# A change to a kernel

A Trainium2 kernel in Tile for eight cores. Each change is traced through the code before it is run; then its result is given, and at the end why.

## The inputs

From the reference program:

~~~python
D_MODEL = 1024
BATCH = 1
SEQ = 512
DEPTH = 2
DIFF_HEADS = 4
DIFF_DH = 64
DIFF_DV = 2 * DIFF_DH
DIFF_QK = DIFF_HEADS * 2 * DIFF_DH
DIFF_WIDTH = DIFF_HEADS * DIFF_DV
ROPE_THETA = 500000.0
ROPE_DIMS = DIFF_DH // 4
Q_BLOCK = 128
CONV_CH = D_MODEL - DIFF_WIDTH
CONV_WIDTH = 3
RET_HEADS = 4
RET_DK = D_MODEL // RET_HEADS
RET_DV = 2 * RET_DK
RET_QK = RET_HEADS * RET_DK
RET_VW = RET_HEADS * RET_DV
RET_CHUNK = 128
RET_ROPE_THETA = 10000.0
D_FF = ((8 * D_MODEL // 3 + 127) // 128) * 128
EVEN_IN = 2 * DIFF_QK + DIFF_WIDTH + 3 * CONV_CH
ODD_IN = 2 * RET_QK + 2 * RET_VW
N_EVEN = (DEPTH + 1) // 2
N_ODD = DEPTH // 2
DEEPNORM_ALPHA = (2.0 * DEPTH) ** 0.25
DEEPNORM_BETA = (8.0 * DEPTH) ** -0.25
LN_EPS = 1e-5
NEG_INF = -1e30
kernel_name = "hybrid_diffattn_shortconv_retention_macaron"
~~~

The reference program's inputs, by name, type and shape, before any split over the cores:

~~~text
x: bfloat16 [1, 512, 1024]
ln_g: bfloat16 [2, 3, 1024]
ln_b: bfloat16 [2, 3, 1024]
ffn_w_in: bfloat16 [2, 2, 1024, 5632]
ffn_w_out: bfloat16 [2, 2, 2816, 1024]
even_w_in: bfloat16 [1, 1024, 3072]
even_w_out: bfloat16 [1, 1024, 1024]
diff_lambda: bfloat16 [1, 4, 64]
diff_norm_g: bfloat16 [1, 128]
conv_w: bfloat16 [1, 3, 512]
odd_w_in: bfloat16 [1, 1024, 6144]
odd_w_out: bfloat16 [1, 2048, 1024]
ret_norm_g: bfloat16 [1, 2048]
~~~

## The kernel

This version passes the check below.

~~~python
import math
import numpy as np
import ml_dtypes
import concourse.bass as bass
from concourse import mybir
F32 = mybir.dt.float32
I32 = mybir.dt.int32
BF = mybir.dt.bfloat16
O = mybir.AluOpType
A = mybir.ActivationFunctionType
X = mybir.AxisListType.X
G = [list(range(8))]
S = 4
FF = 352
ALPHA = 4.0 ** 0.25
EPS = 1e-5
LAMBDA_INIT = 0.8 - 0.6 * math.exp(-0.3 * 0)
SLOT = 1040
def input_shard_spec():
    return {"ffn_w_out": (None, None, ("core_a", "core_b", "hbm"), None)}
def _tables():
    bf = ml_dtypes.bfloat16
    t = {}
    t["ident"] = np.eye(128, dtype=np.float32).astype(bf)
    q = np.arange(128)
    t["tri"] = np.where(q[None, :] <= q[:, None], 0.0, -1e30).astype(bf)
    sel = (np.arange(128)[:, None] % 16 == np.arange(16)[None, :]).astype(np.float32)
    t["sel"] = np.concatenate([sel, 0.5 * sel], 1).astype(bf)
    t["ones"] = np.concatenate([np.full((128, 128), 1.0 / 1024), np.ones((128, 1))], 1).astype(bf)
    r, tt = np.arange(128) // 16, np.arange(128) % 16
    t["pair"] = ((r[:, None] // 2 == r[None, :] // 2) & (tt[:, None] == tt[None, :])).astype(np.float32).__truediv__(512).astype(bf)
    perm = np.zeros((128, 128), np.float32)
    pos = np.arange(512, dtype=np.float32)
    inv = np.exp(np.float32(-math.log(500000.0)) * np.arange(8, dtype=np.float32) * np.float32(2.0 / 16))
    ang = (pos[:, None] * inv[None, :].astype(np.float32)).astype(np.float64)
    ce, se = np.ones((128, 512)), np.zeros((128, 512))
    for b in (0, 64):
        for i in range(8):
            perm[b + 8 + i, b + i] = -1.0
            perm[b + i, b + 8 + i] = 1.0
            for o in (0, 8):
                ce[b + o + i] = np.cos(ang[:, i])
                se[b + o + i] = np.sin(ang[:, i])
    t["perm"] = perm.astype(bf)
    t["ecs"] = np.concatenate([ce, se], 1).astype(np.float32)
    inv = np.exp(np.float32(-math.log(10000.0)) * np.arange(128, dtype=np.float32) * np.float32(2.0 / 256))
    ang = (pos[None, :] * inv[:, None].astype(np.float32)).astype(np.float64)
    t["ocs"] = np.concatenate([np.cos(ang), np.sin(ang)], 1).astype(np.float32)
    d = np.arange(512)[None, :] - np.arange(128)[:, None]
    dec = []
    for h in range(4):
        lg = math.log1p(-2.0 ** (-5.0 - h))
        dec.append(np.where(d >= 0, np.exp(lg * np.maximum(d, 0)), 0.0) / 16.0)
    t["decay"] = np.concatenate(dec, 0).astype(np.float32)
    return t
def kernel(tc, ins, outs):
    nc = tc.nc
    out = outs[0]
    dram = {k: nc.inline_tensor(v, name=f"tab_{k}") for k, v in _tables().items()}
    pid = nc.sync.partition_id()
    pv = nc.vector.partition_id()
    hd = pid // 2
    half = pid % 2
    oth = nc.s_assert_within(pid + 1 - 2 * half, 0, 7)
    with tc.sbuf_pool(name="const", bufs=1) as cst, \
         tc.sbuf_pool(name="weights", bufs=1) as wp, \
         tc.sbuf_pool(name="state", bufs=1) as stp, \
         tc.sbuf_pool(name="work", bufs=1) as wk, \
         tc.psum_pool(name="ps", bufs=1) as ps:
        class Op:
            pass
        class Buf:
            def __init__(self, pool):
                self.pool, self.left, self.tile = pool, 0, None
            def ap(self, dt=F32):
                return self.tile[:] if dt == F32 else self.tile[:].bitcast(dt)
        ops, lastw, readers, ph = [], {}, {}, [0]
        def op(eng, dur, fn, r=(), w=(), top=False, tab=None, paced=0, pre=0, post=0):
            o = Op()
            o.eng, o.dur, o.fn, o.top, o.tab, o.paced, o.pre, o.post = eng, dur, fn, top, tab, paced, pre, post
            o.idx, o.phase, o.deps, o.bufs = len(ops), ph[0], set(), []
            for k in r:
                if k in lastw:
                    o.deps.add(lastw[k])
                readers.setdefault(k, []).append(o)
            for k in w:
                if k in lastw:
                    o.deps.add(lastw[k])
                o.deps.update(q for q in readers.get(k, ()) if q is not o)
                readers[k] = []
                lastw[k] = o
            for k in {*r, *w}:
                if isinstance(k, Buf):
                    k.left += 1
                    o.bufs.append(k)
            ops.append(o)
            return o
        PE, ACT, DVE, POOL, DMA = "PE", "ACT", "DVE", "POOL", "DMA"
        col = 0.5133
        def tD(n):
            return 70 + 1.04 * n
        def tA(n):
            return 85 + 0.77 * n
        def tP(n):
            return 100 + 2.05 * n
        def P():
            return Buf("psum")
        def W():
            return Buf("work")
        last_mm = [None]
        def mm(o, l, r, start, stop):
            last_mm[0] = nc.tensor.matmul(o, l, r, start=start, stop=stop)
        ident = cst.tile([128, 128], BF, name="ident")
        ysend = [stp.tile([128, SLOT], BF, name=f"ysend{s}") for s in range(S)]
        xT = [stp.tile([128, 8, 8, 16], BF, name=f"xT{s}") for s in range(S)]
        xa = [stp.tile([128, 8, 16], F32, name=f"xa{s}") for s in range(S)]
        slots = [stp.tile([128, SLOT], BF, name=f"slots{s}") for s in range(S)]
        xo = [stp.tile([128, 8, 16], BF, name=f"xo{s}") for s in range(S)]
        win = [wp.tile([128, 8, 2, 384], BF, name=f"win{f}") for f in range(3)]
        wout = [wp.tile([128, 3, 1024], BF, name=f"wout{f}") for f in range(3)]
        win.append(win[0])
        wout.append(wout[0])
        const_t = {}
        for name, shape, dt in (("sel", [128, 32], BF), ("ones", [128, 129], BF), ("ecs", [128, 1024], F32),
                                ("perm", [128, 128], BF), ("tri", [128, 128], BF), ("ocs", [128, 1024], F32),
                                ("pair", [128, 128], BF)):
            const_t[name] = cst.tile(shape, dt, name=f"c_{name}")
        sel, ones, ecs, perm, tri, ocs, pair = (const_t[n] for n in ("sel", "ones", "ecs", "perm", "tri", "ocs", "pair"))
        lnraw = cst.tile([48, 2, 128], BF, name="lnraw")
        wE = wp.tile([128, 8, 640], BF, name="wE")
        wEo = wp.tile([128, 1024], BF, name="wEo")
        cw = cst.tile([128, 3], BF, name="cw")
        gv = cst.tile([128, 1], BF, name="gv")
        lamr = cst.tile([1, 4, 64], BF, name="lamr")
        wO = wp.tile([128, 8, 1024], BF, name="wO")
        wOv = wp.tile([128, 8, 256], BF, name="wOv")
        wOo = wp.tile([128, 2, 1024], BF, name="wOo")
        decay = cst.tile([128, 512], F32, name="decay")
        ng = cst.tile([128, 2], BF, name="ng")
        neglam = cst.tile([128, 1], F32, name="neglam")
        gvs = cst.tile([128, 1], F32, name="gvs")
        cwf = cst.tile([128, 3], F32, name="cwf")
        ngf = cst.tile([128, 2], F32, name="ngf")
        lng = cst.tile([128, 2, 6, 8], F32, name="lng")
        lab = cst.tile([128, 6, 8], F32, name="lab")
        mhalf = cst.tile([128, 16], F32, name="mhalf")
        kE = stp.tile([128, 512], BF, name="kE")
        vE = stp.tile([128, S, 128], BF, name="vE")
        uE = stp.tile([128, 514], F32, name="uE")
        kO = stp.tile([128, 2, 512], BF, name="kO")
        vO = stp.tile([128, S, 256], BF, name="vO")
        def per_stream(name, shape, dt):
            return [wk.tile(shape, dt, name=f"{name}{s}") for s in range(S)]
        hT = per_stream("hT", [128, 3, 128], BF)
        zz = per_stream("zz", [128, 8, 2, 16], BF)
        z = per_stream("z", [128, 8, 16], F32)
        t1 = per_stream("t1", [128, 8, 16], F32)
        t2 = per_stream("t2", [128, 8, 16], F32)
        msq = per_stream("msq", [128, 16], F32)
        var = per_stream("var", [128, 16], F32)
        rstd = per_stream("rstd", [128, 16], F32)
        qr = per_stream("qr", [128, 2, 128], BF)
        cat = per_stream("cat", [128, 128], BF)
        dg = per_stream("dg", [128, 2, 128], BF)
        an = per_stream("an", [128, 64], BF)
        sq = per_stream("sq", [128, 2, 128], BF)
        sels = per_stream("sels", [128, 16], BF)
        small = per_stream("small", [128, 8], F32)
        nc.gpsimd.memset(mhalf[:], -0.5)
        for f in range(3):
            nc.gpsimd.memset(win[f][:, :, :, FF:384], 0.0)
        nc.gpsimd.memset(wE[:, :, 384:448], 0.0)
        nc.gpsimd.memset(uE[64:128, 0:2], 0.0)
        for s in range(S):
            nc.gpsimd.memset(ysend[s][:, 1024:SLOT], 0.0)
        anchors = []
        def dma(o, i, at=None):
            d = nc.sync.dma_start(out=o, in_=i)
            if at is not None:
                m = None
                while anchors and anchors[0][0] <= at:
                    m = anchors.pop(0)
                if m is not None:
                    anchors.insert(0, m)
                    tc.add_manual_dep(d.ins, m[1].ins.name,
                                      mybir.DependencyInfo(mybir.DependencyClass.Sync, mybir.DependencyReason.DATA),
                                      reason="spread the loads")
        loads = []
        def load(nbytes, o, i, key, paced=True, slow=1, after=()):
            loads.append((nbytes, o, i, key, paced, slow, after))
        sent = [0]
        def rec_loads():
            ph[0] = -1
            for nbytes, o, i, key, paced, slow, after in loads:
                if paced:
                    sent[0] += nbytes
                op(DMA, slow * nbytes / 334.0 + 30, lambda at, o=o, i=i: dma(o, i, at), r=after, w=key,
                   paced=sent[0] if paced else 0)
        def load_win(f, c0, c1, paced=True, after=()):
            l, j = divmod(f, 2)
            for u in range(2):
                src = ins["ffn_w_in"][l, j, c0 * 128:c1 * 128, bass.ds(pid * FF + u * 2816, FF)]
                load((c1 - c0) * 128 * FF * 2, win[f][:, c0:c1, u, 0:FF], src.rearrange("(c p) f -> p c f", p=128),
                     [("win", f % 3, c // 2, u) for c in range(c0, c1, 2)], paced, 1, after)
        def load_wout(f, paced=True):
            l, j = divmod(f, 2)
            src = ins["ffn_w_out"][l, j]
            load(1 << 19, wout[f][:, 0:2, :], src[0:256, :].rearrange("(m p) f -> p m f", p=128), [("wout", f % 3, 0)], paced)
            load(96 * 2048, wout[f][0:96, 2, :], src[256:352, :], [("wout", f % 3, 1)], paced)
        def load_x(s):
            load(1 << 18, ysend[s][:, 0:1024], ins["x"][0, s * 128:(s + 1) * 128, :], [("ys", s, 0), ("ys", s, 1)], False)
        def const(name, paced=True):
            load(const_t[name].shape[1] * 128 * (4 if name in ("ecs", "ocs") else 2), const_t[name][:], dram[name][:], [name], paced)
        load_x(0)
        load(1 << 15, ident[:], dram["ident"][:], ["ident"], False)
        for c in range(0, 8, 2):
            load_win(0, c, c + 2, False)
            if c == 0:
                load_x(1)
        load_wout(0, False)
        load_x(2)
        load_x(3)
        const("sel", False), const("ones", False)
        for i, nm in ((0, "ln_g"), (1, "ln_b")):
            load(12288, lnraw[:, i, :], ins[nm].rearrange("d l (c p) -> (d l c) p", p=128), [("lnraw", i)], False)
        ew = ins["even_w_in"][0].rearrange("(c p) f -> p c f", p=128)
        for o, src in ((0, hd * 128), (128, hd * 128 + 512), (256, pid * 64 + 2560), (320, pid * 64 + 2048),
                       (448, pid * 64 + 1536), (512, pid * 64 + 1024), (576, oth * 64 + 1024)):
            w = 128 if o < 256 else 64
            load(1024 * w * 2, wE[:, :, o:o + w], ew[:, :, bass.ds(src, w)], [("wE", o)], True, 2)
        const("perm"), const("tri")
        small_dma = nc.allow_non_contiguous_dma(reason="small per-channel vectors")
        load(1 << 13, cw[64:128, :], ins["conv_w"][0, :, bass.ds(pid * 64, 64)].rearrange("k p -> p k"), ["cw"])
        load(1 << 13, gv[0:64, :], ins["diff_norm_g"][:, bass.ds(half * 64, 64)].rearrange("o p -> p o"), ["gv"])
        load(1 << 13, lamr[:], ins["diff_lambda"][:], ["lamr"])
        load(1 << 18, ecs[:, 0:512], dram["ecs"][:, 0:512], [("ecs", 0)])
        load(1 << 18, ecs[:, 512:1024], dram["ecs"][:, 512:1024], [("ecs", 1)])
        load(1 << 17, wEo[0:64, :], ins["even_w_out"][0, bass.ds(pid * 64, 64), :], [("wEo", 0)])
        load(1 << 17, wEo[64:128, :], ins["even_w_out"][0, bass.ds(pid * 64 + 512, 64), :], [("wEo", 1)])
        for c in range(0, 8, 2):
            load_win(1, c, c + 2)
        load_wout(1)
        ow = ins["odd_w_in"][0].rearrange("(c p) f -> p c f", p=128)
        hs = (slice(0, 4), slice(4, 8))
        for h in hs:
            load(1 << 18, wO[:, h, 768:1024], ow[:, h, bass.ds(pid * 256 + 2048, 256)], [("wO", 3, h.start)])
            load(1 << 18, wOv[:, h, :], ow[:, h, bass.ds(oth * 256 + 2048, 256)], [("wOv", h.start)])
        for c in range(0, 8, 2):
            load_win(2, c, c + 2)
        load_wout(2)
        for o, src in ((0, hd * 256), (256, hd * 256 + 1024), (512, pid * 256 + 4096)):
            for h in hs:
                load(1 << 18, wO[:, h, o:o + 256], ow[:, h, bass.ds(src, 256)], [("wO", o // 256, h.start)])
        const("ocs"), const("pair")
        load(1 << 18, decay[:], dram["decay"][bass.ds(hd * 128, 128), :], ["decay"])
        load(1 << 13, ng[:], ins["ret_norm_g"][:, bass.ds(pid * 256, 256)].rearrange("o (j p) -> p (o j)", p=128), ["ng"])
        load(1 << 19, wOo[:], ins["odd_w_out"][0, bass.ds(pid * 256, 256), :].rearrange("(j p) f -> p j f", p=128), ["wOo"])
        def prep_ln():
            tp = P()
            def tr():
                for i in range(2):
                    nc.tensor.transpose(tp.ap(BF)[:, i * 48:(i + 1) * 48], lnraw[:, i, :], ident[0:48, 0:48])
            op(PE, 96 * col, tr, [("lnraw", 0), ("lnraw", 1), "ident"], [tp])
            op(DVE, tD(96), lambda: nc.vector.tensor_copy(lng[:].rearrange("p i k c -> p (i k c)"), tp.ap(BF)[:, 0:96]), [tp], ["lng"])
            op(DVE, tD(48), lambda: nc.vector.tensor_scalar(lab[:], lng[:, 1], ALPHA, None, O.mult), ["lng"], ["lab"])
        def prep_even():
            lp = cst.tile([1, 2, 64], F32, name="lp")
            ls = cst.tile([1, 2], F32, name="ls")
            l1 = cst.tile([1, 1], F32, name="l1")
            on1 = cst.tile([1, 128], F32, name="on1")
            lb = P()
            lv = lamr[:].rearrange("o (a b) f -> o a b f", b=2)
            nc.gpsimd.memset(on1[:], 1.0)
            op(DVE, tD(128), lambda: nc.vector.tensor_tensor(lp[:], lv[:, :, 0, :], lv[:, :, 1, :], O.mult), ["lamr"], ["lp"])
            op(DVE, tD(128), lambda: nc.vector.reduce_sum(ls[:], lp[:], axis=X), ["lp"], ["ls"])
            op(ACT, tA(2), lambda: nc.scalar.activation(ls[:], ls[:], A.Exp), ["ls"], ["ls"], tab="exp")
            def comb():
                nc.vector.tensor_tensor(l1[:], ls[:, 1:2], ls[:, 0:1], O.subtract)
                nc.vector.tensor_scalar(l1[:], l1[:], -LAMBDA_INIT, None, O.add)
            op(DVE, 350, comb, ["ls"], ["l1"])
            op(PE, 300, lambda: nc.tensor.matmul(lb.ap()[:, 0:1], on1[:], l1[:], start=True, stop=True), ["l1"], [lb])
            op(DVE, tD(1), lambda: nc.vector.tensor_copy(neglam[:], lb.ap()[:, 0:1]), [lb], ["neglam"])
            op(DVE, tD(1), lambda: nc.vector.tensor_scalar(gvs[0:64, :], gv[0:64, :], 1.0 - LAMBDA_INIT, None, O.mult), ["gv"], ["gvs"])
            op(DVE, tD(1), lambda: nc.vector.tensor_copy(cwf[64:128, :], cw[64:128, :]), ["cw"], ["cwf"])
            op(DVE, tD(512), lambda: nc.vector.tensor_scalar(wE[:, :, 0:128], wE[:, :, 0:128], 0.125, None, O.mult), [], [("wE", 0)])
        def prep_odd():
            op(DVE, tD(2), lambda: nc.vector.tensor_copy(ngf[:], ng[:]), ["ng"], ["ngf"])
            sm = cst.tile([128, 2, 8], F32, name="wvsum")
            mean = cst.tile([128, 8], F32, name="wvmean")
            for h in hs:
                op(DVE, tD(1024), lambda h=h: nc.vector.reduce_sum(sm[:, 0, h], wO[:, h, 768:1024], axis=X), [("wO", 3, h.start)], [("sm", 0, h.start)])
                op(DVE, tD(1024), lambda h=h: nc.vector.reduce_sum(sm[:, 1, h], wOv[:, h, :], axis=X), [("wOv", h.start)], [("sm", 1, h.start)])
            def comb():
                nc.vector.tensor_tensor(mean[:], sm[:, 0, :], sm[:, 1, :], O.add)
                nc.vector.tensor_scalar(mean[:], mean[:], -1.0 / 512, None, O.mult)
            op(DVE, 350, comb, [("sm", a, h.start) for a in range(2) for h in hs], ["wvmean"])
            for c in range(8):
                op(ACT, tA(256), lambda c=c: nc.scalar.activation(wO[:, c, 768:1024], wO[:, c, 768:1024], A.Identity, bias=mean[:, c:c + 1]),
                   ["wvmean"], [("wO", 3, c // 4 * 4)])
        def xk(s):
            return [("xT", s)]
        def packed(s):
            xc = W()
            op(POOL, 1400, lambda: nc.gpsimd.tensor_copy(xc.ap(BF).rearrange("p (c r t) -> p c r t", c=8, r=8), xT[s][:].rearrange("p r c t -> p c r t")),
               xk(s), [xc])
            return xc
        def out_proj(s, ks, lhs, rhs, lkeys, rkeys):
            for n in range(2):
                y = P()
                def f(y=y, n=n):
                    for i, k in enumerate(ks):
                        mm(y.ap(), lhs(k), rhs(k, n), i == 0, i == len(ks) - 1)
                op(PE, 512 * len(ks) * col, f, [*lkeys, *rkeys], [y])
                op(ACT, tA(512), lambda y=y, n=n: nc.scalar.copy(ysend[s][:, n * 512:(n + 1) * 512], y.ap()), [y], [("ys", s, n)])
        def ffn(f, s, c_outer=False):
            ph[0] += 1
            g, u, sg = P(), P(), W()
            gu = (g, u)
            def chain(i, m, cs, first, final):
                for c in cs:
                    mm(gu[i].ap()[:, m * 128:(m + 1) * 128], win[f][:, c, i, m * 128:(m + 1) * 128], xT[s][:, :, c, :],
                       first and c == cs[0], final and c == cs[-1])
            def silu():
                nc.scalar.activation(sg.ap()[:, 0:384], g.ap()[:, 0:384], A.Silu)
            if c_outer:
                for c in range(0, 8, 2):
                    def two(c=c):
                        for cc in (c, c + 1):
                            for i in range(2):
                                for m in range(3):
                                    chain(i, m, (cc,), cc == 0 and m == 0, cc == 7 and m == 2)
                    op(PE, 12 * 128 * col, two, [*xk(s), *(("win", f % 3, c // 2, i) for i in range(2))], [g, u])
                op(ACT, tA(384), silu, [g], [sg], tab="silu")
            else:
                for i in range(2):
                    for m in range(3):
                        op(PE, 8 * 128 * col, lambda i=i, m=m: chain(i, m, range(8), True, True),
                           [*xk(s), *(("win", f % 3, c, i) for c in range(4))], [gu[i]])
                    if i == 0:
                        op(ACT, tA(384), silu, [g], [sg], tab="silu")
            for a, b in ((0, 2), (2, 3)):
                op(DVE, tD(128 * (b - a)), lambda a=a, b=b: nc.vector.tensor_tensor(
                    hT[s][:, a:b, :].rearrange("p m t -> p (m t)"), u.ap()[:, a * 128:b * 128], sg.ap()[:, a * 128:b * 128], O.mult),
                   [u, sg], [("hT", s, a)])
            kp = (128, 128, 96)
            out_proj(s, (0, 1, 2), lambda m: hT[s][0:kp[m], m, :], lambda m, n: wout[f][0:kp[m], m, n * 512:(n + 1) * 512],
                     [("hT", s, 0), ("hT", s, 2)], [("wout", f % 3, 0), ("wout", f % 3, 1)])
        def power(s, y, v, n, keyr, keyw):
            op(POOL, 560, lambda: nc.gpsimd.tensor_tensor(y, v, mhalf[:, 0:n], O.pow), [keyr], [keyw], top=True)
        def exchange(k, s, scale_half, odd=False, last=False):
            w = SLOT if odd else 1024
            def a2a():
                with tc.collective(replica_groups=G, shared_outs=[slots[s][:]], sems=1, stream=f"a{s}") as cc:
                    inc = cc.remote_dma_broadcast_einops(slots[s][:, 0:w], ysend[s][:, 0:w], remote_sem=cc.sems[0],
                                                         rearrange="R (S t) f -> S (R t) f")
                    cc.wait_inc(cc.sems[0], inc, acquire=[slots[s][:]])
            op(DMA, 728, a2a, [("ys", s, 0), ("ys", s, 1)] + ([("ys", s, 2)] if odd else []), [("slots", s)], top=True, pre=600, post=350)
            sl = sel[:, 16:32] if scale_half else sel[:, 0:16]
            slk = ["sel"]
            if odd:
                pp = P()
                def pairs():
                    for b in range(2):
                        mm(pp.ap()[:, 0:1], pair[:], slots[s][:, 1024 + b:1025 + b], b == 0, b == 1)
                op(PE, 30, pairs, ["pair", ("slots", s)], [pp], top=True)
                sv = small[s]
                op(DVE, tD(1), lambda: nc.vector.tensor_scalar(sv[:, 0:1], pp.ap()[:, 0:1], EPS, None, O.add), [pp], [("sv0", s)])
                power(s, sv[:, 1:2], sv[:, 0:1], 1, ("sv0", s), ("sv1", s))
                op(DVE, tD(16), lambda sl=sl: nc.vector.tensor_scalar(sels[s][:], sl, sv[:, 1:2], None, O.mult), [("sv1", s), "sel"], [("sels", s)])
                sl, slk = sels[s][:], [("sels", s)]
            zp, st = P(), P()
            def zsum():
                for c in range(8):
                    mm(zp.ap()[:, c * 16:(c + 1) * 16], slots[s][:, c * 128:(c + 1) * 128], sl, True, True)
            op(PE, 70, zsum, [("slots", s), *slk], [zp], top=True)
            bc = [128, 8, 16]
            op(DVE, tD(128), lambda: nc.vector.tensor_tensor(z[s][:], zp.ap()[:, 0:128].rearrange("p (c t) -> p c t", c=8), xa[s][:], O.add),
               [zp, ("xa", s)], [("z", s)])
            op(ACT, tA(128), lambda: nc.scalar.activation(zz[s][:, :, 1, :], z[s][:], A.Square), [("z", s)], [("zz1", s)])
            op(POOL, tP(64), lambda: nc.gpsimd.tensor_copy(zz[s][:, :, 0, :], z[s][:]), [("z", s)], [("zz0", s)])
            def stats():
                for c in range(8):
                    mm(st.ap()[:, 0:32], ones[:, 0:128], zz[s][:, c, :, :].rearrange("p a t -> p (a t)"), c == 0, c == 7)
            op(PE, 135, stats, [("zz0", s), ("zz1", s), "ones"], [st], top=True)
            op(ACT, tA(16), lambda: nc.scalar.activation(msq[s][:], st.ap()[:, 0:16], A.Square), [st], [("msq", s)])
            op(DVE, tD(16), lambda: nc.vector.tensor_tensor(var[s][:], st.ap()[:, 16:32], msq[s][:], O.subtract), [st, ("msq", s)], [("var", s)])
            op(DVE, tD(16), lambda: nc.vector.tensor_scalar(var[s][:], var[s][:], 0.0, EPS, O.max, O.add), [("var", s)], [("var", s)])
            power(s, rstd[s][:], var[s][:], 16, ("var", s), ("rstd", s))
            op(DVE, tD(128), lambda: nc.vector.tensor_tensor(t1[s][:], z[s][:], st.ap()[:, 0:16].unsqueeze(1).to_broadcast(bc), O.subtract),
               [("z", s), st], [("t1", s)])
            op(DVE, tD(128), lambda: nc.vector.tensor_tensor(t1[s][:], t1[s][:], lng[:, 0, k, :].unsqueeze(2).to_broadcast(bc), O.mult),
               [("t1", s), "lng"], [("t1", s)])
            op(DVE, tD(128), lambda: nc.vector.tensor_tensor(t2[s][:], t1[s][:], rstd[s][:].unsqueeze(1).to_broadcast(bc), O.mult),
               [("t1", s), ("rstd", s)], [("t2", s)])
            op(DVE, tD(128), lambda: nc.vector.tensor_tensor(xo[s][:], t2[s][:], lng[:, 1, k, :].unsqueeze(2).to_broadcast(bc), O.add),
               [("t2", s), "lng"], [("xo", s)])
            if not last:
                def ag():
                    with tc.collective(replica_groups=G, shared_outs=[xT[s][:]], sems=1, stream=f"g{s}") as cc:
                        inc = cc.remote_dma_broadcast_einops(xT[s][:].rearrange("p r c t -> p r (c t)"),
                                                             xo[s][:].rearrange("p c t -> p (c t)"),
                                                             remote_sem=cc.sems[0], repeat="R p f -> S p R f")
                        cc.wait_inc(cc.sems[0], inc, acquire=[xT[s][:]])
                op(DMA, 728, ag, [("xo", s)], [("xT", s)], top=True, pre=600, post=350)
                def resid():
                    nc.vector.scalar_tensor_tensor(xa[s][:], t2[s][:], ALPHA, lab[:, k, :].unsqueeze(2).to_broadcast(bc), O.mult, O.add)
                op(DVE, tD(128), resid, [("t2", s), "lab"], [("xa", s)])
                return
            tp = P()
            def tr():
                for c in range(8):
                    nc.tensor.transpose(tp.ap(BF)[0:16, c * 128:(c + 1) * 128], xo[s][:, c, :], ident[:])
            op(PE, 1024 * col, tr, [("xo", s), "ident"], [tp], top=True)
            rows = W()
            rk = [rows]
            op(ACT, tA(512), lambda: nc.scalar.copy(rows.ap(BF)[0:16, 0:512], tp.ap(BF)[0:16, 0:512]), [tp], rk)
            op(DVE, tD(512), lambda: nc.vector.tensor_copy(rows.ap(BF)[0:16, 512:1024], tp.ap(BF)[0:16, 512:1024]), [tp, rows], [("rows2", s)])
            fin = slots[s]
            def ag_out():
                with tc.collective(replica_groups=G, shared_outs=[fin[:]], sems=1, stream=f"g{s}") as cc:
                    inc = cc.remote_dma_broadcast_einops(fin[:, 0:1024], rows.ap(BF)[0:16, :], remote_sem=cc.sems[0], repeat="R t f -> S (R t) f")
                    cc.wait_inc(cc.sems[0], inc, acquire=[fin[:]])
                nc.sync.dma_start(out=out[0, s * 128:(s + 1) * 128, :], in_=fin[:, 0:1024])
            op(DMA, 1500, ag_out, [rows, ("rows2", s)], [("slots", s)], top=True, pre=600, post=2500)
        def even(s):
            ph[0] += 1
            t0 = s * 128
            nk = t0 + 128
            pr, vp, qkb = P(), P(), W()
            xc = packed(s)
            weo = (0, 128, 256, 384)
            def proj(m):
                for c in range(8):
                    mm(pr.ap()[:, m * 128:(m + 1) * 128], wE[:, c, m * 128:(m + 1) * 128], xT[s][:, :, c, :], c == 0, c == 7)
            wkey = ([("wE", 0)], [("wE", 128)], [("wE", 256), ("wE", 320)], [("wE", 448)])
            for m in range(4):
                op(PE, 1024 * col, lambda m=m: proj(m), [*xk(s), *wkey[m]], [pr])
                if m == 1:
                    op(ACT, tA(256), lambda: nc.scalar.copy(qkb.ap(BF)[:, 0:256], pr.ap()[:, 0:256]), [pr], [qkb])
            def pv_():
                for c in range(8):
                    mm(vp.ap()[:, 0:128], xc.ap(BF)[:, c * 128:(c + 1) * 128], wE[:, c, 512:640], c == 0, c == 7)
            op(PE, 1024 * col, pv_, [xc, ("wE", 512), ("wE", 576)], [vp])
            op(PE, 256 * col, lambda: mm(vp.ap()[:, 128:384], perm[:], qkb.ap(BF)[:, 0:256], True, True), [qkb, "perm"], [vp])
            op(ACT, tA(128), lambda: nc.scalar.copy(vE[:, s, :], vp.ap()[:, 0:128]), [vp], [("vE", s)])
            bc = [128, 2, 128]
            r1, r2 = W(), W()
            def v3(t, a, n):
                return t[:, a:a + n * 128].rearrange("p (b t) -> p b t", b=n)
            op(DVE, tD(256), lambda: nc.vector.tensor_tensor(v3(r1.ap(), 0, 2), v3(pr.ap(), 0, 2), ecs[:, t0:nk].unsqueeze(1).to_broadcast(bc), O.mult),
               [pr, ("ecs", 0)], [r1])
            op(DVE, tD(256), lambda: nc.vector.tensor_tensor(v3(r2.ap(), 0, 2), v3(vp.ap(), 128, 2), ecs[:, 512 + t0:512 + nk].unsqueeze(1).to_broadcast(bc), O.mult),
               [vp, ("ecs", 1)], [r2])
            op(DVE, tD(128), lambda: nc.vector.tensor_tensor(qr[s][:, 0, :], r1.ap()[:, 0:128], r2.ap()[:, 0:128], O.add), [r1, r2], [("qr", s)])
            op(DVE, tD(128), lambda: nc.vector.tensor_tensor(kE[:, t0:nk], r1.ap()[:, 128:256], r2.ap()[:, 128:256], O.add), [r1, r2], [("kE", s)])
            cx, cy, ct = W(), W(), W()
            hi = slice(64, 128)
            op(ACT, tA(128), lambda: nc.scalar.copy(cx.ap()[hi, 0:128], pr.ap()[0:64, 256:384]), [pr], [cx])
            op(DVE, tD(128), lambda: nc.vector.tensor_tensor(uE[hi, 2 + t0:2 + nk], pr.ap()[hi, 256:384], cx.ap()[hi, 0:128], O.mult), [pr, cx], [("uE", s)])
            uk = [("uE", s)] + ([("uE", s - 1)] if s else []) + ["cwf"]
            def conv():
                y, t = cy.ap()[hi, 0:128], ct.ap()[hi, 0:128]
                nc.gpsimd.tensor_scalar(y, uE[hi, t0:nk], cwf[hi, 0:1], None, O.mult)
                for i in (1, 2):
                    nc.gpsimd.tensor_scalar(t, uE[hi, t0 + i:nk + i], cwf[hi, i:i + 1], None, O.mult)
                    nc.gpsimd.tensor_tensor(y, y, t, O.add)
            op(POOL, 1700, conv, uk, [cy, ct])
            op(DVE, tD(128), lambda: nc.vector.tensor_tensor(cat[s][hi, :], pr.ap()[hi, 384:512], cy.ap()[hi, 0:128], O.mult), [pr, cy], [("cat1", s)])
            pb = W()
            sm = small[s]
            for b in range(2):
                rows = slice(b * 64, b * 64 + 64)
                sc = P()
                def score(sc=sc, rows=rows):
                    mm(sc.ap()[:, 0:nk], qr[s][rows, 0, :], kE[rows, 0:nk], True, False)
                    mm(sc.ap()[:, t0:nk], ident[:], tri[:], False, True)
                op(PE, (nk + 128) * col, score, [("qr", s), *(("kE", i) for i in range(s + 1)), "ident", "tri"], [sc], top=True)
                op(DVE, tD(nk), lambda b=b, sc=sc: nc.vector.reduce_max(sm[:, b:b + 1], sc.ap()[:, 0:nk], axis=X, negate=True), [sc], [("mx", s, b)])
                op(ACT, tA(nk), lambda b=b, sc=sc: nc.scalar.activation(pb.ap(BF)[:, b * 512:b * 512 + nk], sc.ap()[:, 0:nk], A.Exp, bias=sm[:, b:b + 1], accum_out=sm[:, 2 + b:3 + b]),
                   [sc, ("mx", s, b)], [pb, ("ssum", s, b)], tab="exp")
            op(DVE, tD(2), lambda: nc.vector.reciprocal(sm[:, 4:6], sm[:, 2:4]), [("ssum", s, 0), ("ssum", s, 1)], [("rec", s)])
            op(DVE, tD(64), lambda: nc.vector.tensor_scalar(dg[s][:, 0, :], ident[:], sm[:, 4:5], None, O.mult), [("rec", s), "ident"], [("dg", s, 0)])
            op(DVE, tD(64), lambda: nc.vector.tensor_scalar(dg[s][:, 1, :], ident[:], sm[:, 5:6], neglam[:], O.mult, O.mult), [("rec", s), "ident", "neglam"], [("dg", s, 1)])
            at, av, ats = P(), P(), W()
            def combine():
                for kb in range(s + 1):
                    for b in range(2):
                        mm(at.ap()[:, kb * 128:(kb + 1) * 128], pb.ap(BF)[:, b * 512 + kb * 128:b * 512 + (kb + 1) * 128], dg[s][:, b, :], b == 0, b == 1)
            op(PE, 2 * nk * col, combine, [pb, ("dg", s, 0), ("dg", s, 1)], [at], top=True)
            op(ACT, tA(nk), lambda: nc.scalar.copy(ats.ap(BF)[:, 0:nk], at.ap()[:, 0:nk]), [at], [ats])
            def pvm():
                for kb in range(s + 1):
                    mm(av.ap()[:, 0:128], ats.ap(BF)[:, kb * 128:(kb + 1) * 128], vE[:, kb, :], kb == 0, kb == s)
            op(PE, nk * col, pvm, [ats, *(("vE", i) for i in range(s + 1))], [av], top=True)
            op(ACT, tA(128), lambda: nc.scalar.activation(sq[s][:, 0, :], av.ap()[:, 0:128], A.Square, accum_out=sm[:, 6:7]), [av], [("sq", s), ("ss", s)])
            op(DVE, tD(1), lambda: nc.vector.tensor_scalar(sm[:, 6:7], sm[:, 6:7], 1.0 / 128, EPS, O.mult, O.add), [("ss", s)], [("ss", s)])
            power(s, sm[:, 7:8], sm[:, 6:7], 1, ("ss", s), ("rs", s))
            op(DVE, tD(64), lambda: nc.vector.tensor_scalar(an[s][:], av.ap()[:, 0:64], sm[:, 7:8], None, O.mult), [av, ("rs", s)], [("an", s)])
            tp = P()
            op(PE, 128 * col, lambda: nc.tensor.transpose(tp.ap(BF)[0:64, 0:128], an[s][:], ident[:]), [("an", s), "ident"], [tp], top=True)
            op(DVE, tD(128), lambda: nc.vector.tensor_scalar(cat[s][0:64, :], tp.ap(BF)[0:64, 0:128], gvs[0:64, :], None, O.mult), [tp, "gvs"], [("cat0", s)])
            out_proj(s, (0,), lambda k: cat[s][:], lambda k, n: wEo[:, n * 512:(n + 1) * 512], [("cat0", s), ("cat1", s)], [("wEo", 0), ("wEo", 1)])
        def odd(s):
            ph[0] += 1
            t0 = s * 128
            nk = t0 + 128
            pr, gp = P(), P()
            xc = packed(s)
            def proj(o, p, m, a):
                for c in range(8):
                    mm(p.ap()[:, m * 128:(m + 1) * 128], wO[:, c, a:a + 128], xT[s][:, :, c, :], c == 0, c == 7)
            for m in range(4):
                op(PE, 1024 * col, lambda m=m: proj(None, pr, m, m * 128), [*xk(s), ("wO", m // 2, 0), ("wO", m // 2, 4)], [pr])
            def pv_():
                for c in range(8):
                    mm(gp.ap()[:, 256:512], xc.ap(BF)[:, c * 128:(c + 1) * 128], wO[:, c, 768:1024], c == 0, c == 7)
            for m in range(2):
                op(PE, 1024 * col, lambda m=m: proj(None, gp, m, 512 + m * 128), [*xk(s), ("wO", 2, 0), ("wO", 2, 4)], [gp])
            sg = W()
            op(ACT, tA(256), lambda: nc.scalar.activation(sg.ap()[:, 0:256], gp.ap()[:, 0:256], A.Silu), [gp], [sg], tab="silu")
            op(PE, 2048 * col, pv_, [xc, ("wO", 3, 0), ("wO", 3, 4)], [gp])
            op(ACT, tA(256), lambda: nc.scalar.copy(vO[:, s, :], gp.ap()[:, 256:512]), [gp], [("vO", s)])
            r1, r2 = W(), W()
            bc = [128, 4, 128]
            def rot(r, tab):
                nc.vector.tensor_tensor(r.ap().rearrange("p (b t) -> p b t", b=4), pr.ap().rearrange("p (b t) -> p b t", b=4),
                                        ocs[:, tab + t0:tab + nk].unsqueeze(1).to_broadcast(bc), O.mult)
            op(DVE, tD(512), lambda: rot(r1, 0), [pr, "ocs"], [r1])
            op(DVE, tD(512), lambda: rot(r2, 512), [pr, "ocs"], [r2])
            for o, a, b, f, key in ((lambda: qr[s][:, 0, :], 0, 1, O.subtract, ("qr", s, 0)), (lambda: qr[s][:, 1, :], 1, 0, O.add, ("qr", s, 1)),
                                    (lambda: kO[:, 0, t0:nk], 2, 3, O.subtract, ("kO", s, 0)), (lambda: kO[:, 1, t0:nk], 3, 2, O.add, ("kO", s, 1))):
                op(POOL, tP(128), lambda o=o, a=a, b=b, f=f: nc.gpsimd.tensor_tensor(o(), r1.ap()[:, a * 128:(a + 1) * 128], r2.ap()[:, b * 128:(b + 1) * 128], f),
                   [r1, r2], [key])
            sc, yv, scb = P(), P(), W()
            def score():
                for kb in range(s + 1):
                    d = s - kb
                    for j in range(2):
                        mm(sc.ap()[:, d * 128:(d + 1) * 128], kO[:, j, kb * 128:(kb + 1) * 128], qr[s][:, j, :], j == 0, j == 1)
            op(PE, 2 * nk * col, score, [("qr", s, 0), ("qr", s, 1), *(("kO", i, j) for i in range(s + 1) for j in range(2))], [sc], top=True)
            op(DVE, tD(nk), lambda: nc.vector.tensor_tensor(scb.ap(BF)[:, 0:nk], sc.ap()[:, 0:nk], decay[:, 0:nk], O.mult), [sc, "decay"], [scb])
            def pvm():
                for j in range(2):
                    for kb in range(s + 1):
                        d = s - kb
                        mm(yv.ap()[:, j * 128:(j + 1) * 128], vO[:, kb, j * 128:(j + 1) * 128], scb.ap(BF)[:, d * 128:(d + 1) * 128], kb == 0, kb == s)
            op(PE, 2 * nk * col, pvm, [scb, *(("vO", i) for i in range(s + 1))], [yv], top=True)
            op(ACT, tA(256), lambda: nc.scalar.activation(sq[s][:], yv.ap()[:, 0:256].rearrange("p (j t) -> p j t", j=2), A.Square), [yv], [("sq", s)])
            zT = dg[s]
            for j in range(2):
                op(DVE, tD(128), lambda j=j: nc.vector.scalar_tensor_tensor(zT[:, j, :], yv.ap()[:, j * 128:(j + 1) * 128], ngf[:, j:j + 1], sg.ap()[:, j * 128:(j + 1) * 128], O.mult, O.mult),
                   [yv, sg, "ngf"], [("dg", s, j)])
            ssp = P()
            def sums():
                for j in range(2):
                    mm(ssp.ap()[:, 0:1], sq[s][:, j, :], ones[:, 128:129], j == 0, j == 1)
            op(PE, 20, sums, [("sq", s), "ones"], [ssp], top=True)
            def hilo():
                nc.vector.tensor_copy(ysend[s][:, 1024:1025], ssp.ap()[:, 0:1])
                nc.vector.tensor_tensor(ysend[s][:, 1025:1026], ssp.ap()[:, 0:1], ysend[s][:, 1024:1025], O.subtract)
            op(DVE, 300, hilo, [ssp], [("ys", s, 2)])
            out_proj(s, (0, 1), lambda j: zT[:, j, :], lambda j, n: wOo[:, j, n * 512:(n + 1) * 512], [("dg", s, 0), ("dg", s, 1)], ["wOo"])
        def start(s):
            ph[0] += 1
            tp = P()
            def tr():
                for c in range(8):
                    nc.tensor.transpose(tp.ap(BF)[:, c * 128:(c + 1) * 128], ysend[s][:, c * 128:(c + 1) * 128], ident[:])
            op(PE, 1024 * col * (1.6 if s == 0 else 1), tr, [("ys", s, 0), ("ys", s, 1), "ident"], [tp])
            for hf, eng, nm in ((0, nc.scalar.copy, ACT), (1, nc.vector.tensor_copy, DVE)):
                cs = slice(hf * 4, hf * 4 + 4)
                op(nm, 550, lambda cs=cs, eng=eng: eng(xT[s][:, :, cs, :].rearrange("p r c t -> p c r t"),
                                                       tp.ap(BF).rearrange("p (c r t) -> p c r t", c=8, r=8)[:, cs]),
                   [tp, ("xT0", s, 0)] if hf else [tp], [("xT0", s, hf)] if hf == 0 else [("xT", s)])
            ops[-1].deps.add(ops[-2])
            op(DVE, tD(128), lambda: nc.vector.tensor_scalar(xa[s][:], xT[s][:, bass.ds(pv, 1), :, :].rearrange("p r c t -> p (r c) t"), ALPHA, None, O.mult),
               [("xT", s)], [("xa", s)])
        rec_loads()
        ph[0] = 0
        for s in range(S):
            start(s)
            ffn(0, s, c_outer=s < 2)
            if s == 0:
                prep_ln()
            exchange(0, s, True)
        loads.clear()
        for c in range(0, 8, 2):
            load_win(3, c, c + 2)
        load_wout(3)
        rec_loads()
        ph[0] = 100
        for s in range(S):
            if s == 0:
                prep_even()
            even(s)
            exchange(1, s, False)
            ffn(1, s)
            exchange(2, s, True)
            ffn(2, s)
            exchange(3, s, True)
            if s == 0:
                prep_odd()
            odd(s)
            exchange(4, s, False, odd=True)
            ffn(3, s)
            exchange(5, s, True, last=True)
        NB = {"psum": 8, "work": 10}
        tiles = {"psum": [ps.tile([128, 512], F32, name=f"bank{i}") for i in range(8)],
                 "work": [wk.tile([128, 512], F32, name=f"wbuf{i}") for i in range(NB["work"])]}
        free = {p: [(0.0, i) for i in range(n)] for p, n in NB.items()}
        RATE = 0.24 * 1024
        users, waits = {}, {}
        for o in ops:
            waits[o.idx] = len(o.deps)
            for d in o.deps:
                users.setdefault(d.idx, []).append(o)
        cand = [o for o in ops if not o.deps]
        for o in cand:
            o.ready = 0.0
        clock = {PE: 0.0, ACT: 0.0, DVE: 0.0, POOL: 0.0, DMA: 1800.0}
        born, table = {}, None
        order = []
        while cand:
            best = None
            for o in cand:
                t = max(o.ready + o.pre, clock[o.eng])
                if o.paced:
                    t = max(t, 9000 + o.paced / RATE)
                for b in o.bufs:
                    if b.tile is None:
                        t = max(t, min(free[b.pool])[0] if free[b.pool] else 1e12)
                born.setdefault(o.phase, t)
                key = (t, not o.top, born[o.phase] if o.phase >= 0 else 1e12, o.idx)
                if best is None or key < best[0]:
                    best = (key, o)
            (t, *_), o = best
            assert t < 1e11, "no buffer"
            cand.remove(o)
            dur = o.dur
            if o.tab and o.tab != table:
                table = o.tab
                dur += 1300
            o.start, o.end = t, t + dur
            clock[o.eng] = o.end
            for b in o.bufs:
                if b.tile is None:
                    slot = min(free[b.pool])
                    free[b.pool].remove(slot)
                    b.slot, b.tile = slot[1], tiles[b.pool][slot[1]]
                b.left -= 1
                if b.left == 0:
                    free[b.pool].append((o.end + 60, b.slot))
            o.tiles = [(b, b.tile) for b in o.bufs]
            order.append(o)
            for q in users.get(o.idx, ()):
                waits[q.idx] -= 1
                lat = o.post + (0 if o.eng == q.eng == PE else 130 if o.eng == q.eng else 110)
                q.ready = max(getattr(q, "ready", 0.0), o.end + lat)
                if not waits[q.idx]:
                    cand.append(q)
        assert len(order) == len(ops)
        print('MODEL', max(o.end for o in order), {e: sum(o.dur for o in order if o.eng == e) for e in clock}, flush=True)
        E = mybir.EngineType
        with small_dma, tc.manual_schedule(engines={E.PE,E.Activation,E.DVE,E.SP,E.Pool}):
            for o in order:
                for b, t in o.tiles:
                    b.tile = t
                if o.eng == PE:
                    last_mm[0] = None
                if o.eng == DMA and not o.top:
                    o.fn(o.start - 1800 if o.paced else None)
                else:
                    o.fn()
                if o.eng == PE and last_mm[0] is not None:
                    anchors.append((o.end, last_mm[0]))
~~~

## The check

Each version is built for the chip and then run in the instruction-level simulator with its race detector on. The run must end, and the outputs must be finite and agree with the reference within bounds. A version can fail by a data race, a semaphore race, a deadlock, NaN or inf, wrong values, a read of memory that it has not written, or a refusal by the build. The simulator fills memory that was never written with NaN and refuses most reads of bytes that still belong to an earlier tile. Tile gives a tile its slot at its first write; tiles of one tag take their slots in the order in which the code first writes them, while other ready work may be reordered; a deadlock over slots is found when the kernel is built.

## Change 1, to the kernel above

~~~diff
--- before.py
+++ after.py
@@ -21,6 +21,7 @@
 def _tables():
     bf = ml_dtypes.bfloat16
     t = {}
+    t["id16"] = np.eye(16, dtype=np.float32)
     t["ident"] = np.eye(128, dtype=np.float32).astype(bf)
     q = np.arange(128)
     t["tri"] = np.where(q[None, :] <= q[:, None], 0.0, -1e30).astype(bf)
@@ -143,7 +144,7 @@
         ngf = cst.tile([128, 2], F32, name="ngf")
         lng = cst.tile([128, 2, 6, 8], F32, name="lng")
         lab = cst.tile([128, 6, 8], F32, name="lab")
-        mhalf = cst.tile([128, 16], F32, name="mhalf")
+        mhalf = cst.tile([128, 1], F32, name="mhalf")
         kE = stp.tile([128, 512], BF, name="kE")
         vE = stp.tile([128, S, 128], BF, name="vE")
         uE = stp.tile([128, 514], F32, name="uE")
@@ -156,9 +157,6 @@
         z = per_stream("z", [128, 8, 16], F32)
         t1 = per_stream("t1", [128, 8, 16], F32)
         t2 = per_stream("t2", [128, 8, 16], F32)
-        msq = per_stream("msq", [128, 16], F32)
-        var = per_stream("var", [128, 16], F32)
-        rstd = per_stream("rstd", [128, 16], F32)
         qr = per_stream("qr", [128, 2, 128], BF)
         cat = per_stream("cat", [128, 128], BF)
         dg = per_stream("dg", [128, 2, 128], BF)
@@ -166,6 +164,7 @@
         sq = per_stream("sq", [128, 2, 128], BF)
         sels = per_stream("sels", [128, 16], BF)
         small = per_stream("small", [128, 8], F32)
+        id16 = cst.tile([16, 16], F32, name="id16")
         nc.gpsimd.memset(mhalf[:], -0.5)
         for f in range(3):
             nc.gpsimd.memset(win[f][:, :, :, FF:384], 0.0)
@@ -221,6 +220,7 @@
         load_x(2)
         load_x(3)
         const("sel", False), const("ones", False)
+        load(1 << 10, id16[:], dram["id16"][:], ["id16"], False)
         for i, nm in ((0, "ln_g"), (1, "ln_b")):
             load(12288, lnraw[:, i, :], ins[nm].rearrange("d l (c p) -> (d l c) p", p=128), [("lnraw", i)], False)
         ew = ins["even_w_in"][0].rearrange("(c p) f -> p c f", p=128)
@@ -295,13 +295,13 @@
                 nc.vector.tensor_scalar(mean[:], mean[:], -1.0 / 512, None, O.mult)
             op(DVE, 350, comb, [("sm", a, h.start) for a in range(2) for h in hs], ["wvmean"])
             for c in range(8):
-                op(ACT, tA(256), lambda c=c: nc.scalar.activation(wO[:, c, 768:1024], wO[:, c, 768:1024], A.Identity, bias=mean[:, c:c + 1]),
+                op(ACT, 400, lambda c=c: nc.scalar.activation(wO[:, c, 768:1024], wO[:, c, 768:1024], A.Identity, bias=mean[:, c:c + 1]),
                    ["wvmean"], [("wO", 3, c // 4 * 4)])
         def xk(s):
             return [("xT", s)]
         def packed(s):
             xc = W()
-            op(POOL, 1400, lambda: nc.gpsimd.tensor_copy(xc.ap(BF).rearrange("p (c r t) -> p c r t", c=8, r=8), xT[s][:].rearrange("p r c t -> p c r t")),
+            op(POOL, 976, lambda: nc.gpsimd.tensor_copy(xc.ap(BF).rearrange("p (c r t) -> p c r t", c=8, r=8), xT[s][:].rearrange("p r c t -> p c r t")),
                xk(s), [xc])
             return xc
         def out_proj(s, ks, lhs, rhs, lkeys, rkeys):
@@ -346,7 +346,7 @@
             out_proj(s, (0, 1, 2), lambda m: hT[s][0:kp[m], m, :], lambda m, n: wout[f][0:kp[m], m, n * 512:(n + 1) * 512],
                      [("hT", s, 0), ("hT", s, 2)], [("wout", f % 3, 0), ("wout", f % 3, 1)])
         def power(s, y, v, n, keyr, keyw):
-            op(POOL, 560, lambda: nc.gpsimd.tensor_tensor(y, v, mhalf[:, 0:n], O.pow), [keyr], [keyw], top=True)
+            op(POOL, 505, lambda: nc.gpsimd.tensor_tensor(y, v, mhalf[:, 0:n], O.pow), [keyr], [keyw], top=True)
         def exchange(k, s, scale_half, odd=False, last=False):
             w = SLOT if odd else 1024
             def a2a():
@@ -376,22 +376,27 @@
             bc = [128, 8, 16]
             op(DVE, tD(128), lambda: nc.vector.tensor_tensor(z[s][:], zp.ap()[:, 0:128].rearrange("p (c t) -> p c t", c=8), xa[s][:], O.add),
                [zp, ("xa", s)], [("z", s)])
-            op(ACT, tA(128), lambda: nc.scalar.activation(zz[s][:, :, 1, :], z[s][:], A.Square), [("z", s)], [("zz1", s)])
+            op(ACT, 200, lambda: nc.scalar.activation(zz[s][:, :, 1, :], z[s][:], A.Square), [("z", s)], [("zz1", s)])
             op(POOL, tP(64), lambda: nc.gpsimd.tensor_copy(zz[s][:, :, 0, :], z[s][:]), [("z", s)], [("zz0", s)])
             def stats():
-                for c in range(8):
-                    mm(st.ap()[:, 0:32], ones[:, 0:128], zz[s][:, c, :, :].rearrange("p a t -> p (a t)"), c == 0, c == 7)
-            op(PE, 135, stats, [("zz0", s), ("zz1", s), "ones"], [st], top=True)
-            op(ACT, tA(16), lambda: nc.scalar.activation(msq[s][:], st.ap()[:, 0:16], A.Square), [st], [("msq", s)])
-            op(DVE, tD(16), lambda: nc.vector.tensor_tensor(var[s][:], st.ap()[:, 16:32], msq[s][:], O.subtract), [st, ("msq", s)], [("var", s)])
-            op(DVE, tD(16), lambda: nc.vector.tensor_scalar(var[s][:], var[s][:], 0.0, EPS, O.max, O.add), [("var", s)], [("var", s)])
-            power(s, rstd[s][:], var[s][:], 16, ("var", s), ("rstd", s))
+                for i in range(2):
+                    for c in range(8):
+                        mm(st.ap()[0:16, 16 + i:17 + i], zz[s][:, c, i, :], ones[:, 0:1], c == 0, c == 7)
+                for c in range(8):
+                    mm(st.ap()[:, 0:16], ones[:, 0:128], zz[s][:, c, 0, :], c == 0, c == 7)
+            op(PE, 90, stats, [("zz0", s), ("zz1", s), "ones"], [st], top=True)
+            v = small[s]
+            op(DVE, 65, lambda: nc.vector.tensor_scalar(v[0:16, 0:1], st.ap()[0:16, 16:17], st.ap()[0:16, 16:17], None, O.mult), [st], [("v0", s)])
+            op(DVE, 65, lambda: nc.vector.tensor_scalar(v[0:16, 1:2], st.ap()[0:16, 17:18], v[0:16, 0:1], 0.0, O.subtract, O.max), [st, ("v0", s)], [("v1", s)])
+            op(POOL, 505, lambda: nc.gpsimd.scalar_tensor_tensor(v[0:16, 2:3], v[0:16, 1:2], EPS, mhalf[0:16, 0:1], O.add, O.pow), [("v1", s)], [("v2", s)], top=True)
             op(DVE, tD(128), lambda: nc.vector.tensor_tensor(t1[s][:], z[s][:], st.ap()[:, 0:16].unsqueeze(1).to_broadcast(bc), O.subtract),
                [("z", s), st], [("t1", s)])
             op(DVE, tD(128), lambda: nc.vector.tensor_tensor(t1[s][:], t1[s][:], lng[:, 0, k, :].unsqueeze(2).to_broadcast(bc), O.mult),
                [("t1", s), "lng"], [("t1", s)])
-            op(DVE, tD(128), lambda: nc.vector.tensor_tensor(t2[s][:], t1[s][:], rstd[s][:].unsqueeze(1).to_broadcast(bc), O.mult),
-               [("t1", s), ("rstd", s)], [("t2", s)])
+            op(PE, 60, lambda: nc.tensor.matmul(st.ap()[:, 32:48], v[0:16, 2:3].to_broadcast([16, 128]), id16[:], start=True, stop=True),
+               [("v2", s), "id16"], [st], top=True)
+            op(DVE, tD(128), lambda: nc.vector.tensor_tensor(t2[s][:], t1[s][:], st.ap()[:, 32:48].unsqueeze(1).to_broadcast(bc), O.mult),
+               [("t1", s), st], [("t2", s)])
             op(DVE, tD(128), lambda: nc.vector.tensor_tensor(xo[s][:], t2[s][:], lng[:, 1, k, :].unsqueeze(2).to_broadcast(bc), O.add),
                [("t2", s), "lng"], [("xo", s)])
             if not last:
@@ -464,7 +469,7 @@
                 for i in (1, 2):
                     nc.gpsimd.tensor_scalar(t, uE[hi, t0 + i:nk + i], cwf[hi, i:i + 1], None, O.mult)
                     nc.gpsimd.tensor_tensor(y, y, t, O.add)
-            op(POOL, 1700, conv, uk, [cy, ct])
+            op(POOL, 3*574+2*409, conv, uk, [cy, ct])
             op(DVE, tD(128), lambda: nc.vector.tensor_tensor(cat[s][hi, :], pr.ap()[hi, 384:512], cy.ap()[hi, 0:128], O.mult), [pr, cy], [("cat1", s)])
             pb = W()
             sm = small[s]
@@ -529,7 +534,7 @@
             op(DVE, tD(512), lambda: rot(r2, 512), [pr, "ocs"], [r2])
             for o, a, b, f, key in ((lambda: qr[s][:, 0, :], 0, 1, O.subtract, ("qr", s, 0)), (lambda: qr[s][:, 1, :], 1, 0, O.add, ("qr", s, 1)),
                                     (lambda: kO[:, 0, t0:nk], 2, 3, O.subtract, ("kO", s, 0)), (lambda: kO[:, 1, t0:nk], 3, 2, O.add, ("kO", s, 1))):
-                op(POOL, tP(128), lambda o=o, a=a, b=b, f=f: nc.gpsimd.tensor_tensor(o(), r1.ap()[:, a * 128:(a + 1) * 128], r2.ap()[:, b * 128:(b + 1) * 128], f),
+                op(POOL, 409, lambda o=o, a=a, b=b, f=f: nc.gpsimd.tensor_tensor(o(), r1.ap()[:, a * 128:(a + 1) * 128], r2.ap()[:, b * 128:(b + 1) * 128], f),
                    [r1, r2], [key])
             sc, yv, scb = P(), P(), W()
             def score():
~~~

### Trace

1. The hunks in order.
 - `_tables` gains `id16`, a 16x16 fp32 identity.
 - `mhalf` shrinks from [128,16] to [128,1].
 - Tiles `msq`, `var` and `rstd` go.
 - `id16` is a new [16,16] F32 tile in `cst`, with one unpaced load under key `"id16"`.
 - Durations change: wO bias 400, `packed` 976, `power` 505, Square 200, conv 3*574+2*409 = 2540, rotation sums 409.
 - `stats` becomes three matmul groups in the bank of `st`: columns 16 and 17 on partitions 0:16, then columns 0:16 on all partitions.
 - The variance chain moves to `small[s][0:16, 0:3]`: two DVE ops and one POOL op.
 - A new fp32 matmul writes `st` columns 32:48, and `t2` reads them.

2. Removed names: does anything still read them? `msq`, `var` and `rstd` appeared only in the replaced lines of `exchange`. `mhalf[:, 0:n]` is still used by `power`; its remaining calls pass n = 1 (`sv[:, 1:2]` in the odd exchange, `sm[:, 7:8]` in `even`). The call with 16 is gone. `memset(mhalf[:], -0.5)` writes all 128x1. The new `mhalf[0:16, 0:1]` lies inside. Closed.

3. `id16`: who writes it first? `load(1 << 10, id16[:], dram["id16"][:], ["id16"], False)` sits before the first `rec_loads()`, so the DMA op is recorded with `w=["id16"]`, 16 rows of 64 bytes, fp32 to fp32. The matmul lists `"id16"` as read, so it depends on that op and is emitted after it; Tile then waits on the DMA. The full tile is written.

4. `stats` arithmetic. For i = 0, c = 0..7: stationary `zz[s][:, c, 0, :]` is [128,16], moving `ones[:, 0:1]` is [128,1] of 1/1024, output [16,1] at column 16. That is the mean of z per token, over 8 x 128 = 1024 channels. For i = 1, column 17 holds the mean of z squared. The last group gives the mean of z broadcast to 128 partitions in columns 0:16. Shapes agree, both operands are bf16, and K = 128.

5. Do the groups destroy each other? On the written-bits, the Trainium skill's PSUM page says that a `first_mm` matmul clears bits over the 2 KiB bank in the quadrants written, not data. Group 0 ends at c = 7 before group 1 starts, and group 1 ends before the third starts, since TensorE matmuls run in program order. No open group loses its bits. Column 16 keeps its finished sum. In the third group, c = 0 clears all four quadrants and overwrites columns 0:16; c = 1..7 accumulate there. The later `start=True` matmul on 32:48 clears bits again, while 0:17 are finished data. Sound.

6. The DVE operands. `tensor_scalar(v[0:16,0:1], st[0:16,16:17], st[0:16,16:17], None, O.mult)` has its tensor input in PSUM and also its pointer scalar. Is that two PSUM inputs? The same page limits VectorE to one tensor input from PSUM and says that pointer scalars do not count. Both are fp32 starting at partition 0. The result is mean squared. The second computes (E[z²] - v0) max 0.0, one PSUM tensor, one SBUF pointer scalar and an immediate. Order is in0 minus scalar, the wanted sign.

7. The POOL op: `scalar_tensor_tensor(v[0:16,2:3], v[0:16,1:2], EPS, mhalf[0:16,0:1], O.add, O.pow)` gives (var + EPS)^(-0.5). All operands are SBUF, so the ban on PSUM for GpSimd is met. `O.pow` was already executed on this engine through `tensor_tensor`. Whether this engine carries the fused form is something the Trainium skill does not say; no printed line refuses it. The base is at least 1e-5, so no inf or NaN.

8. The broadcast matmul: stationary `v[0:16,2:3].to_broadcast([16,128])`, K = 16, M = 128, step 0 within the partition; moving `id16`, [16,16]. Out[m,n] = sum over k of v[k]·id16[k,n] = v[n]. This is rstd per token on every partition, the layout that `t2` needs. Both operands are fp32, as in the existing `on1`/`l1` matmul. Output is 16 columns inside one bank. `t2` then has one PSUM tensor input (`st[:, 32:48]` broadcast) and one SBUF tensor, legal.

9. Can this matmul write the bank while DVE reads it? Its op has `w=[st]`, so its dependencies include the readers of `st`: v0, v1 and the first `t1` subtraction, all recorded earlier. `t2` reads `st` after it. On the chip, Tile serialises same-bank accesses of two engines within a tensor. No unordered pair.

10. `small[s]` is now shared with attention under unrelated keys: ("v0",s) against ("mx",s,b), ("ssum",s,b), ("sv0",s). The list scheduler sees no direct edge, so could it emit them in the wrong order? Exchange 0 to `even`: v2 -> matmul -> t2 -> xo -> `ag` -> ("xT",s) -> proj -> score -> mx. v0 and v1 precede v2, so all of them precede. `even` to exchange 1: the Exp bias reads feed pb, the reads of columns 2:6 feed rec and dg, and column 7 feeds an -> cat0 -> `out_proj` -> a2a -> zsum -> z -> stats -> v0. In the odd exchange: sv0 -> sv1 -> sels -> zsum -> z -> stats -> v0, so column 1 is read before v1 rewrites it. Exchange 3 to exchange 4 runs through `ag`, `odd` and the a2a. The path is data-dependent every time, and streams have separate tiles.

11. Does any read of `small` now meet foreign rows? `mx` and sv0 write all 128 partitions before their reads; the 16-row v reads touch only rows just written. Closed.

12. Slots. `st` now lives until `t2`, not until the first subtraction. The ops in between (POOL, PE into the same bank, DVE) request no new buffer themselves, but the `t1` multiply reads `lng`, and `prep_ln`, which writes it, takes a bank; the longer hold likely adds no circular need. Changed durations alter the greedy order; conv takes `cy` and `ct` together while the check looks at one free slot, so a short work pool would raise at build. Ten buffers exist. Whether the new order reaches that state needs the full model run; no line shows that it does. Emission stays topological, so no engine cycle arises.

13. Wait removal: the dropped `msq`, `var` and `rstd` chain is replaced edge for edge by v0, v1, v2 and the matmul. The resid op still reads `t2` and `lab`. The last-exchange branch uses `xo` as before.

14. Weighing: no certain fault was found. The riskiest new access is the reuse of `small[s]` columns 0:3 under separate keys; the chain through `("xT", s)` and `("slots", s)` closes it. Residual risks are the fused POOL op, the zero-step fp32 stationary operand and the reshuffled slot order, all of which would show as a build refusal. The forecast is a pass.

Verdict before the run: it passes the check (chance of passing: 82 in 100).

### Result

The version was refused by the build.

~~~text
ValueError: I-569: Engine Pool is invalid for TensorScalarPtr instruction. Must be DVE. A scalar_tensor_tensor runs only on the Vector engine (DVE), and the compiler refuses the program. Use nc.vector.scalar_tensor_tensor
~~~

## Trying a fix

The message I-569 says that `scalar_tensor_tensor` becomes a TensorScalarPtr instruction, that Pool cannot run it, and that only DVE can. Change 1 set this off with `nc.gpsimd.scalar_tensor_tensor(v[0:16, 2:3], v[0:16, 1:2], EPS, mhalf[0:16, 0:1], O.add, O.pow)`, which fuses the addition of EPS with the power. The other two printed `scalar_tensor_tensor` calls, in `resid` and for `zT`, already use `nc.vector`. A repair can supply max(var, 0) + EPS to a Pool form that the passing kernel used, `tensor_tensor` with `O.pow`. The DVE pair can deliver it without another op: v0 = mean*mean - EPS, then max(E - v0, EPS), which equals max(var, 0) + EPS. Moving the fused call to DVE would instead rest on a power that no printed line runs there.

~~~diff
--- before.py
+++ after.py
@@ -387,7 +387,7 @@
             op(PE, 90, stats, [("zz0", s), ("zz1", s), "ones"], [st], top=True)
             v = small[s]
-            op(DVE, 65, lambda: nc.vector.tensor_scalar(v[0:16, 0:1], st.ap()[0:16, 16:17], st.ap()[0:16, 16:17], None, O.mult), [st], [("v0", s)])
-            op(DVE, 65, lambda: nc.vector.tensor_scalar(v[0:16, 1:2], st.ap()[0:16, 17:18], v[0:16, 0:1], 0.0, O.subtract, O.max), [st, ("v0", s)], [("v1", s)])
-            op(POOL, 505, lambda: nc.gpsimd.scalar_tensor_tensor(v[0:16, 2:3], v[0:16, 1:2], EPS, mhalf[0:16, 0:1], O.add, O.pow), [("v1", s)], [("v2", s)], top=True)
+            op(DVE, 65, lambda: nc.vector.tensor_scalar(v[0:16, 0:1], st.ap()[0:16, 16:17], st.ap()[0:16, 16:17], EPS, O.mult, O.subtract), [st], [("v0", s)])
+            op(DVE, 65, lambda: nc.vector.tensor_scalar(v[0:16, 1:2], st.ap()[0:16, 17:18], v[0:16, 0:1], EPS, O.subtract, O.max), [st, ("v0", s)], [("v1", s)])
+            op(POOL, 505, lambda: nc.gpsimd.tensor_tensor(v[0:16, 2:3], v[0:16, 1:2], mhalf[0:16, 0:1], O.pow), [("v1", s)], [("v2", s)], top=True)
             op(DVE, tD(128), lambda: nc.vector.tensor_tensor(t1[s][:], z[s][:], st.ap()[:, 0:16].unsqueeze(1).to_broadcast(bc), O.subtract),
                [("z", s), st], [("t1", s)])
~~~

The refused instruction is gone, and Pool now runs the form that `power` uses, on 16 partitions. Its base is at least EPS, so the result stays finite. Keys, durations and the op count are unchanged, so the greedy order and the slots stay as they were in the refused version. The remaining risk is a fault hidden by the refusal: the PSUM pointer scalar, the zero-step fp32 stationary operand, or an ordering over `small[s]`. The traced chains make a pass likely. Chance of passing: 85 in 100.

The patched version passed the check.

The run confirms that the refusal is gone and that the version builds and passes in the simulator; the patched version was not run on a chip. The patch cures the fault for the check, with no op or wait added. It gives up only the fusing of the EPS addition into the Pool op. The Pool op and the two DVE edits were run together, so none of them is proven alone.

## Why change 1 failed

The rule that decides the case comes from the build's message: legality goes by instruction and engine, and a `scalar_tensor_tensor` runs only on the Vector engine. Operand memory, shapes and values play no part. Before the change, `exchange` added EPS in a DVE `tensor_scalar` and `power` sent Pool only a two-input `tensor_tensor`, so these lines never asked Pool for the fused form.

On a chip. The build refuses this version, so no program exists and nothing reaches a chip.

The trace in hindsight. Step 7 stopped short, and the weighing in step 14 went wrong. Step 7 met the right line, verified memory, the base and `O.pow`, and left the fused form open with "no printed line refuses it". That an ALU operation is accepted in a Pool `tensor_tensor` does not make every instruction form carrying it legal on that engine.

The printed code gave a warning. The earlier kernel's Pool compute and memory calls are `memset`, `tensor_copy`, `tensor_tensor` and `tensor_scalar`, while both existing `scalar_tensor_tensor` calls are on `nc.vector`. That is a reason for doubt, though not a rule.

Step 14 did list the fused POOL op as a possible build refusal, yet ranked the reuse of `small[s]` as riskiest and forecast a pass. Its other residual risks, the zero-step stationary operand and the new slot order, come from lines that the patch left alone; the patched version passed with them. Step 5 has one range short: the finished columns before the last matmul are 0:18, not 0:17, since column 17 holds the mean of z squared; its conclusion stands.

To carry over. When a change issues a fused instruction on an engine where the kernel has not used it, check that this instruction form is allowed on that engine. An ALU operation already accepted there in a simpler form does not establish it.
